# A change to a kernel

A Trainium2 kernel in raw Bass for eight cores. Each change is traced through the code before it is run; then its result is given, and at the end why.

## The inputs

From the reference program:

~~~python
D_MODEL = 1024
BATCH = 4
SEQ = 4096
DEPTH = 1
N_META = 16
CONV_WIDTH = D_MODEL
CONV_KERNEL = 31
POOL_WIDTH = D_MODEL
POOL_WINDOWS = (2, 4, 8, 16)
N_POOL_GROUPS = len(POOL_WINDOWS)
POOL_GROUP_DIM = POOL_WIDTH // N_POOL_GROUPS
N_BRANCHES = 2
D_FF = int(math.ceil(8 * D_MODEL / 3 / 256) * 256)
D_IN = 2 * CONV_WIDTH + POOL_WIDTH + N_BRANCHES * D_MODEL
RMS_EPS = 1e-6
LN_EPS = 1e-5
kernel_name = "hybrid_conv_pool_gated_encoder_block"
def setup_inputs(seed: int = 0) -> dict:
    key = jax.random.key(seed)
    ks = jax.random.split(key, 24)
    f32 = jnp.float32
    L, D = DEPTH, D_MODEL
    def nrm(k, shape, fan_in):
        return jax.random.normal(k, shape, f32) * (fan_in ** -0.5)
    def gain(k, shape):
        return 1.0 + 0.05 * jax.random.normal(k, shape, f32)
    return {
        "x": jax.random.normal(ks[0], (BATCH, SEQ, D), f32),
        "meta_tokens": jax.random.normal(ks[1], (N_META, D), f32),
        "g_mix": gain(ks[2], (L, D)),
        "w_in": nrm(ks[3], (L, D, D_IN), D),
        "b_gate": 0.02 * jax.random.normal(ks[4], (L, N_BRANCHES * D), f32),
        "w_dw": nrm(ks[5], (L, CONV_KERNEL, CONV_WIDTH), CONV_KERNEL),
        "b_dw": 0.02 * jax.random.normal(ks[6], (L, CONV_WIDTH), f32),
        "ln_g": gain(ks[7], (L, CONV_WIDTH)),
        "ln_b": 0.02 * jax.random.normal(ks[8], (L, CONV_WIDTH), f32),
        "w_conv_out": nrm(ks[9], (L, CONV_WIDTH, D), CONV_WIDTH),
        "w_pool": nrm(ks[10], (L, N_POOL_GROUPS, POOL_GROUP_DIM, POOL_GROUP_DIM), POOL_GROUP_DIM),
        "pool_scale": gain(ks[11], (L, POOL_WIDTH)),
        "w_pool_out": nrm(ks[12], (L, POOL_WIDTH, D), POOL_WIDTH),
        "w_o": nrm(ks[13], (L, D, D), D),
        "g_ffn": gain(ks[14], (L, D)),
        "w_ffn_gate": nrm(ks[15], (L, D, D_FF), D),
        "w_ffn_up": nrm(ks[16], (L, D, D_FF), D),
        "w_ffn_down": nrm(ks[17], (L, D_FF, D), D_FF),
        "g_final": gain(ks[18], (D,)),
    }
~~~

## The kernel

This version passes the check below. Parts that the changes do not touch are left out, as marked.

~~~python
import numpy as np
import ml_dtypes
import concourse.bass as bass
import concourse.mybir as mybir
from concourse.bass_utils import run_bass_kernel_spmd
F32 = mybir.dt.float32
BF16 = mybir.dt.bfloat16
ALU = mybir.AluOpType
AF = mybir.ActivationFunctionType
D = 1024
KC = 8
SEQ = 4096
BATCH = 4
NMETA = 16
DFF = 2816
NFC = DFF // 128
NCORES = 8
TOK = 2048
TT = 1024
NT = TOK // TT
NB = 2
HALO = 16
HALF = (TOK + 2 * HALO) // 2
HW = 528
XROWS = TOK + 2 * HALO
WINS = (2, 4, 8, 16)
RMS_EPS = 1e-6
LN_EPS = 1e-5
RING = 16
UNIT = 1024
REPN = 7 * HW + 524
ROWT = 104
NROW = XROWS // ROWT
BLK = 416
NBLK = XROWS // BLK
PC_BGA, PC_BGB, PC_LNG, PC_LNB, PC_PSC, PC_BDW, PC_EPS = 0, 8, 16, 32, 48, 56, 72
PC_COLS = 73
P1_STEPS = """
v3 v3 p6 v3 x2 v3 x2 v3 x2 k0
v4 x2 v4 x2 v4 p7 v4 x2 k1
v4 x2 v5 x2 v5 x2 v5 x2 p4 k2
v5 x2 v5 x2 v6 x4 p5 k3
v6 x2 v6 x2 v6 x2 v6 x2 k4
v7 v7 p2 x1 v7 x2 k5
v7 x2 v7 x1 k6
p3 x3 c7 x3 S1 e7 p0/ T p0/ S2 x2 S3 x2 n0 n1 p1 n2 n3 x4 M n4 n5 n6 n7
""".split()
NSG = 4
PE_VT = (6, 7)
def schedule():
    st = [("gain",), ("chain", 0, 0), ("chain", 0, 1), ("prod", 0, 0)]
    def row(n):
        if n + 2 < NROW:
            st.append(("chain", 0, n + 2))
        st.append(("ut", 0, n))
        if n + 1 < NROW:
            st.append(("prod", 0, n + 1))
    for n in range(4):
        row(n)
    for b in range(NBLK):
        for c, more in ((0, (4,)), (1, (5,)), (2, (6, 7))):
            st.append(("vg", 0, c, b))
            for d in more:
                if 4 * b + d < NROW:
                    row(4 * b + d)
    st += [("vgdone", 0, c) for c in range(3)] + [("upark", 0)]
    blocks, due = {}, []
    def pools(c, k):
        for _ in range(k):
            b = blocks[c] = blocks.get(c, -1) + 1
            st.append(("pool", 0, c, b))
        if b == NBLK - 1:
            due.extend(("pass", 0, c, half, j) for half in range(2) for j in range(c // 2 + 2))
    for s in P1_STEPS:
        k = int(s[1:2] or 0) if s not in ("T", "M") else 0
        if s[0] == "v":
            b = blocks[s] = blocks.get(s, -1) + 1
            st.append(("vg", 0, k, b))
            if b == NBLK - 1:
                st.append(("vgdone", 0, k))
        elif s[0] == "p":
            pools(k, NBLK if len(s) == 2 else 2 if k not in blocks else 3)
        elif s[0] == "x":
            st.extend(due[:k])
            del due[:k]
        elif s[0] == "k":
            st += [("conv", 0, k, 0), ("conv", 0, k, 1)]
        elif s == "M":
            st += [("merge", 0, g) for g in range(4)]
        else:
            st += [{"c": ("conv", 0, k, 0), "e": ("conv", 0, k, 1), "S": ("S%d" % k, 0), "T": ("stats", 0), "n": ("norm", 0, k)}[s[0]]]
    assert not due
    st.append(("S1", 1))
    pairs = [(c, b) for c in range(KC) for b in range(NB)]
    for i in range(NT):
        st += [("gates", i) + p for p in pairs[:NSG]]
        if i == 0:
            st += [("stats", 1), ("S2", 1), ("S3", 1), ("aload", 0, 0), ("aload", 0, 1), ("spark", 1)]
        st += [("po", i) + p for p in pairs[:2]]
        for n, p in enumerate(pairs):
            st.append(("co", i) + p)
            if n + NSG < 16:
                st.append(("gates", i) + pairs[n + NSG])
            if n + 2 < 16:
                st.append(("po", i) + pairs[n + 2])
            if n == 9:
                st += [("xres", i, t) for t in range(3)]
        for s in range(8):
            st.append(("wo", i, s))
            if s:
                st.append(("vchain", i, s - 1))
            if s:
                st.append(("vprod", i, s - 1))
        st += [("vchain", i, 7), ("wodone", i), ("ffn", i, 0, 0), ("ffn", i, 1, 0), ("vt", i, 6), ("vprod", i, 7), ("vt", i, 7),
               ("ffn", i, 0, 1), ("ffn", i, 1, 1)]
        nxt = i + 1 < NT
        if nxt:
            st += [("uload", i + 1), ("sload", 1), ("dload", 1, 0), ("dload", 1, 1)]
        for f in range(2, NFC):
            st += [("ffn", i, f, 0), ("ffn", i, f, 1)]
            if nxt and f % 2 == 1 and f < 19:
                c = (f - 3) // 2
                st.append(("norm", 1, c))
                if c + 2 < KC:
                    st.append(("dload", 1, c + 2))
# ... lines 126 to 130 left out
STEPS = schedule()
def units_of(st):
    k, a = st[0], st[1:]
    if k == "vg":
        return [f"gate{a[1]}", f"val{a[1]}"]
    if k == "co":
        return [f"co{a[1]}"]
    if k == "wo":
        return [f"wo{c}" for c in range(KC)]
    if k == "ffn":
        return [f"fg{a[1]}", f"fu{a[1]}"]
    if k == "down":
        return [f"fd{a[1]}_{t}" for t in range(NFC // 2)]
    names = {"pool": ("pool",), "conv": ("cw",), "gates": ("gA", "gB"), "merge": ("pw", "qw")}.get(k, ())
    return [f"{n}{a[1]}" for n in names]
# ... lines 146 to 172 left out
GROUPS = [g for st in STEPS for g in groups_of(st)]
G = {key: n for n, (key, _) in enumerate(GROUPS)}
ORD = {}
for _key, _stream in GROUPS:
    ORD[_key] = 1 + sum(s == _stream for _, s in GROUPS[:G[_key]])
SEQ_U = []
FREE = {}
# ... lines 180 to 186 left out
TAKE = {k: li for li, k in enumerate(SEQ_U)}
UNITS = list(dict.fromkeys(n for _, n in SEQ_U))
NU = len(UNITS)
SLOW = {(i, f"fd0_{t}"): (NFC // 2) * i + t + 1 for i in range(NT) for t in range(NFC // 2)}
LAST_USE = {}
for _n, _st in enumerate(STEPS):
    for _u in units_of(_st):
        LAST_USE[_st[1], _u] = _n
NORMS = []
SQUARES = []
# ... lines 197 to 208 left out
NI = {k: n for n, k in enumerate(NORMS)}
SI = {k: n for n, k in enumerate(SQUARES)}
VROWS = [k for k in NORMS if k[0] == "v"]
UB = {k: n % 3 for n, k in enumerate(VROWS)}
BY_PE = {k for k in VROWS if k[2] in PE_VT}
TR = {k: 16 * sum(x not in BY_PE and UB[x] == UB[k] for x in VROWS[:n + 1]) for n, k in enumerate(VROWS)}
VG = [st[1:] for st in STEPS if st[0] == "vg"]
POOLS = list(dict.fromkeys(st[2] for st in STEPS if st[0] == "pool"))
PO_N = {c: n for n, c in enumerate(POOLS)}
PASSES = {c: 2 * sum(x // 2 + 1 for x in POOLS[:n]) for n, c in enumerate(POOLS)}
AT = (0, 1, 2, 0, 1, 0, 1, 0)
AT_N = [sum(AT[x] == AT[c] for x in range(c + 1)) for c in range(KC)]
CV = [st[2:] for st in STEPS if st[0] == "conv"]
SUMS = [cv for cv in CV if cv[0]]
XUSES = (3, 3, 2)
def sg_before(a):
    n = VG.index(a)
    return max(0, n - 1)
def build_nc():
    nc = bass.Bass("TRN2", target_bir_lowering=False)
    xe = nc.dram_tensor("xe", [XROWS, D], F32, kind="ExternalInput")
    wst = nc.dram_tensor("wst", [NU, 128, UNIT], F32, kind="ExternalInput")
    wpt_d = nc.dram_tensor("wpt", [128, 4 * 512], F32, kind="ExternalInput")
    pc_d = nc.dram_tensor("pc", [128, PC_COLS], F32, kind="ExternalInput")
    gb_d = nc.dram_tensor("gb", [128, 3 * D], F32, kind="ExternalInput")
    id_d = nc.dram_tensor("ident", [128, 128], BF16, kind="ExternalInput")
    sel_d = nc.dram_tensor("sel", [128, 128], F32, kind="ExternalInput")
    ic_d = nc.dram_tensor("invc", [128, 32], F32, kind="ExternalInput")
    a_d = nc.dram_tensor("a_scr", [NT * KC, 2, 128, HW], BF16, kind="Internal")
    u_d = nc.dram_tensor("u_scr", [128, KC, NB, 512], BF16, kind="Internal")
    m_d = nc.dram_tensor("m_scr", [KC, 128, NB * 512], BF16, kind="Internal")
    n_d = nc.dram_tensor("n_scr", [NT * KC, 128, 1024], BF16, kind="Internal")
    c_d = nc.dram_tensor("c_scr", [KC, 128, 1024], F32, kind="Internal")
    s_d = nc.dram_tensor("s_scr", [2, 128, 512], F32, kind="Internal")
    gm_d = nc.dram_tensor("gm", [1, D], F32, kind="ExternalInput")
    out_d = nc.dram_tensor("out", [TOK, D], F32, kind="ExternalOutput")
    base0 = (nc.sbuf_base + 63) // 64 * 64
    top = nc.sbuf_top
    def alloc_at(name, shape, dt, off):
        return nc.alloc_sbuf_tensor_at(name, list(shape), dt, offset=off)
    class Area:
        def __init__(self, start, end):
            self.cur = start
            self.end = end
        def get(self, name, shape, dt):
            size = int(np.prod(shape[1:])) * mybir.dt.size(dt)
            off = self.cur
            self.cur += (size + 63) // 64 * 64
            assert self.cur <= self.end, (name, self.cur, self.end)
            return alloc_at(name, shape, dt, off)
        def hole(self, size):
            off = self.cur
            self.cur += size
            assert self.cur <= self.end, (size, self.cur, self.end)
            return Area(off, off + size)
# ... lines 264 to 271 left out
    stats = fix.get("stats", [128, len(NORMS), 4], F32)
# ... lines 273 to 291 left out
    x0 = [alloc_at(f"x0_{s}", [128, D], F32, r_d.cur + 4 * D * s) for s in range(8)]
# ... lines 293 to 298 left out
    rep = [r_rep.get(f"rep{i}", [128, 8 * HW], BF16) for i in range(2)]
# ... lines 300 to 320 left out
    sq = r_s.get("sq", [128, 2, 512], F32)
# ... lines 322 to 324 left out
    mean = r_n.get("mean", [128, 512], F32)
    rstd = r_n.get("rstd", [128, 512], F32)
# ... lines 327 to 334 left out
    psum = [nc.alloc_psum_tensor(f"ps{i}", [128, 512], F32) for i in range(8)]
    def bank(key):
        return psum[G[key] % 8]
    def sem(name):
        return nc.alloc_semaphore(name)
    s_mm, s_dt = sem("s_mm"), sem("s_dt")
    s_ev = {name: sem("s_" + name) for name in dict.fromkeys(x for _, x in GROUPS)}
    s_sq, s_me, s_rs, s_nrm = sem("s_sq"), sem("s_me"), sem("s_rs"), sem("s_nrm")
    s_cq, s_acc, s_sum = sem("s_cq"), sem("s_acc"), sem("s_sum")
    s_pass, s_edge, s_m2T, s_mB = (sem("s_" + x) for x in ("pass", "edge", "m2T", "mB"))
    s_const, s_wps = sem("s_const"), sem("s_wps")
    s_mean, s_root, s_rstd, s_sub, s_mul, s_swish = (sem("s_" + x) for x in ("mean", "root", "rstd", "sub", "mul", "swish"))
    s_mg = sem("s_mg")
    d_sp, d_sl = sem("d_sp"), sem("d_sl")
    d_cp = [sem(f"d_cp{i}") for i in range(2)]
    d_cl = [sem(f"d_cl{i}") for i in range(2)]
    d_gm = sem("d_gm")
# ... lines 352 to 356 left out
    d_x0 = [sem(f"d_x0{i}") for i in range(8)]
    d_out = [sem(f"d_out{i}") for i in range(8)]
    d_as = [[sem(f"d_as{i}{b}") for b in range(3)] for i in range(NT)]
    d_rep = [sem(f"d_rep{i}") for i in range(2)]
    d_n = [[sem(f"d_n{i}{c}") for c in range(KC)] for i in range(NT)]
    d_act = [sem(f"d_act{o}") for o in range(2)]
    d_up, d_ub, d_m2 = sem("d_up"), sem("d_ub"), sem("d_m2")
    d_mp = [sem(f"d_mp{i}") for i in range(2)]
    d_tr = [sem(f"d_tr{i}") for i in range(3)]
    def wt(i, name):
        return ring[TAKE[i, name] % RING]
    def pcc(col, c):
        return pc[:, col + c:col + c + 1]
    def conv_out(c, hf):
        return dB[c % 2] if hf else d_sb[:, c, :, :]
    def ln_in(i, c):
        return (lb[c % 2][:], lbh[c % 2][:]) if i else (d_sb[:, c, :, :], ash[:, c, :, :])
    def added(c, hf):
        return 2 * (SUMS.index((c, hf)) + 1)
    def stat(key):
        n = NI[key]
        return [stats[:, n, k:k + 1] for k in range(4)]
    def norm_rows(key):
        return ROWT if key[0] == "u" else 128
    def tensor_program(e):
        def begin(key):
            g = G[key]
            if g >= 8:
                before, stream = GROUPS[g - 8]
                e.wait_ge(s_ev[stream], ORD[before])
            return psum[g % 8]
        def have(i, name):
            li = TAKE[i, name]
            e.wait_ge(d_w[li % RING], 16 * (li // RING + 1))
            return ring[li % RING]
        def mm8(out, w, rhs_of):
            for k in range(KC):
                m = e.matmul(out, lhsT=w[:, k * 128:(k + 1) * 128], rhs=rhs_of(k), start=(k == 0), stop=(k == KC - 1))
            return m
        u2 = uT[:].rearrange("p k a m -> p k (a m)")
        for st in STEPS:
# ... lines 398 to 410 left out
            elif kind == "vg":
                c, b = st[2], st[3]
                e.wait_ge(s_ev["ut"], 4 * b + 4)
                for name in ("gate", "val"):
                    w = have(i, f"{name}{c}")
                    o = begin((name,) + st[1:])
                    mm8(o[:, 0:BLK], w, lambda k: u2[:, k, b * BLK:(b + 1) * BLK]).then_inc(s_mm, 1)
            elif kind == "gain":
                e.wait_ge(s_const, 2)
                e.wait_ge(d_gm, 16)
                for h in range(2):
# ... lines 422 to 425 left out
                w = have(i, f"pool{c}")
                o = begin(st)
                mm8(o[:, 0:BLK], w, lambda k: u2[:, k, b * BLK:(b + 1) * BLK]).then_inc(s_mm, 1)
            elif kind == "conv":
                c, n = st[2], st[3]
                w = have(i, f"cw{c}")
                e.wait_ge(d_rep[n], 32 * (c + 1))
                for r in range(2):
                    o = begin(("conv", i, c, n, r))
                    for q in range(4):
                        for j in range(4):
                            g = 4 * r + j
                            m = e.matmul(o[32 * j:32 * j + 32, :], lhsT=w[:, (4 * g + q) * 32:(4 * g + q) * 32 + 32],
# ... lines 439 to 509 left out
            elif kind == "down":
                h, q = st[2], st[3]
                if h == 0:
                    e.wait_ge(s_ev["fT"], ORD["fu", i, NFC - 1, q])
                tiles = range(4 * q, 4 * q + 4)
                def part(s, o, t):
                    w = have(i, f"fd{h}_{t}") if q == 0 and s == 0 else wt(i, f"fd{h}_{t}")
                    for j in range(2):
                        m = e.matmul(o[:], lhsT=fT[:, 2 * t + j, s * 128:(s + 1) * 128], rhs=w[:, j * 512:(j + 1) * 512],
                                     start=(t == 0 and j == 0), stop=(t == NFC // 2 - 1 and j == 1))
                    return m
# ... lines 521 to 535 left out
    def scalar_program(e):
        def square(key, src, n, acc, scratch):
            if SI[key] > 0:
                e.wait_ge(s_sq, SI[key])
            e.activation(out=scratch, in_=src, func=AF.Square, scale=1.0 / 32.0, accum_out=acc[0:n, :]).then_inc(s_sq, 1)
        for st in STEPS:
            kind, i = st[0], st[1] if len(st) > 1 else 0
            if kind == "gain":
                for h in range(2):
                    e.wait_ge(s_mm, G["gain", h] + 1)
                    e.activation(out=gb[:, 0, h * 512:(h + 1) * 512], in_=bank(("gain", h))[:], func=AF.Copy).then_inc(s_ev["gain"], 1)
            elif kind == "chain":
                idx = st[2]
                e.wait_ge(d_x0[idx % 8], 16 * (idx // 8 + 1))
                square(("u", i, idx), x0[idx % 8][0:ROWT, :], ROWT, stat(("u", i, idx))[0], sqj0[0:ROWT, :])
            elif kind == "upark":
                e.wait_ge(d_wpt, 16)
                e.wait_ge(d_pc, 16)
                for g in range(4):
                    for ee in range(2):
                        x = e.activation(out=wps[:, g, ee * 256:ee * 256 + 256], in_=wpt[:, g, ee * 256:ee * 256 + 256],
                                         func=AF.Copy, scale=pcc(PC_PSC, 2 * g + ee))
                    x.then_inc(s_wps, 1)
                e.activation(out=hbg[:], in_=pc[:, PC_BGA:PC_BGA + 16], func=AF.Copy, scale=0.5).then_inc(s_wps, 1)
            elif kind == "vchain":
                s = st[2]
                e.wait_ge(s_ev["wo"], ORD["wo", i, s, 1])
                square(("v", i, s), h1[s][:], 128, stat(("v", i, s))[0], sqj[:])
            elif kind in ("ut", "vt"):
                n = norm_rows((kind[0],) + st[1:])
                c0 = st[2] * n
                dst = uT[:].rearrange("p k a m -> p k (a m)") if kind == "ut" else vT
                e.wait_ge(s_mm, G[st] + 1)
                src3 = bank(st).bitcast(BF16)[:].rearrange("p (k c) -> p k c", k=KC)[:, :, 0:n]
                e.activation(out=dst[:, :, c0:c0 + n], in_=src3, func=AF.Copy).then_inc(s_ev[kind], 1)
            elif kind == "vg":
                key = ("gate",) + st[1:]
# ... lines 573 to 575 left out
                e.activation(out=sg[VG.index(st[1:]) % 2][:], in_=bank(key)[:, 0:BLK], func=AF.Tanh,
                             scale=0.5).then_inc(s_ev["sg"], 1)
            elif kind == "pool":
                c, b = st[2], st[3]
# ... lines 580 to 583 left out
                e.wait_ge(s_mm, G[st] + 1)
                e.activation(out=p2[:, b * BLK:(b + 1) * BLK], in_=bank(st)[:, 0:BLK], func=AF.Copy).then_inc(s_ev["psb"], 1)
            elif kind == "conv":
                c, hf = st[2], st[3]
# ... lines 588 to 593 left out
                for r in range(2):
                    key = ("conv", i, c, hf, r)
                    e.wait_ge(s_mm, G[key] + 1)
                    e.activation(out=conv_out(c, hf)[:, r, :], in_=bank(key)[:], func=AF.Identity, bias=pcc(PC_BDW, 2 * c + r),
                                 scale=0.5).then_inc(s_ev["dv"], 1)
                if c == 0:
                    dst = acc_qB if hf else acc_q
# ... lines 601 to 604 left out
                e.wait_ge(s_ev["dv"], ORD["conv", i, c, hf, 1])
                e.activation(out=dst[:], in_=conv_out(c, hf)[:] if hf else conv_out(c, hf), func=AF.Square).then_inc(s_cq, 1)
            elif kind == "merge":
                g = st[2]
                for k2 in range(2):
                    for h in range(2):
                        key = ("merge", i, g, k2, h)
                        e.wait_ge(s_mm, G[key] + 1)
                        e.activation(out=wm[:, 2 * g + k2, h * 512:(h + 1) * 512], in_=bank(key)[:],
                                     func=AF.Copy).then_inc(s_ev["wm"], 1)
            elif kind == "stats":
                key = ("st", i, 0)
                e.wait_ge(s_acc, added(KC - 1, i))
                if i:
                    e.wait_ge(s_mul, KC)
                e.wait_ge(s_mm, G[key] + 1)
                e.activation(out=mean[:], in_=bank(key)[:], func=AF.Copy, scale=1.0 / D).then_inc(s_mean, 1)
                e.activation(out=rstd[:], in_=bank(key)[:], func=AF.Square, scale=1.0 / D).then_inc(s_ev["msq"], 1)
            elif kind == "S2":
                e.wait_ge(s_ev["var"], i + 1)
                e.activation(out=rstd[:], in_=rstd[:], func=AF.Sqrt, bias=pcc(PC_EPS, 0), scale=1.0).then_inc(s_root, 1)
            elif kind == "norm":
                c = st[2]
                e.wait_ge(s_mul, KC * i + c + 1)
                src, dst = ln_in(i, c)
                for r in range(2):
                    e.activation(out=dst[:, r, 0:512], in_=src[:, r, :], func=AF.Silu, bias=pcc(PC_LNB, 2 * c + r),
                                 scale=pcc(PC_LNG, 2 * c + r)).then_inc(s_swish, 1)
            elif kind == "gates":
                c, b = st[2], st[3]
                n = 2 * c + b
                if n == 0:
                    e.wait_ge(s_wps, 5)
                    if i == 0:
                        e.wait_ge(s_ev["aT"], len(VG))
                        for half in range(2):
                            for k in range(2):
                                e.wait_ge(d_as[half][k], 16 * AT.count(k))
                        for k in range(2):
                            e.wait_ge(d_mp[k], 64)
                    else:
                        e.wait_ge(s_ev["fT"], ORD["fu", i - 1, NFC - 1, 1])
                if n >= NSG:
                    e.wait_ge(s_mg, 16 * i + n - NSG + 1)
                for ab in range(2):
                    key = ("g",) + st[1:] + (ab,)
                    e.wait_ge(s_mm, G[key] + 1)
                    e.activation(out=(sgA, sgB)[ab][n % NSG][:], in_=bank(key)[:], func=AF.Tanh,
                                 bias=hbg[:, 8 * ab + c:8 * ab + c + 1], scale=0.5).then_inc(s_ev["gt"], 1)
            elif kind == "ffn":
                key = ("fg",) + st[1:]
# ... lines 656 to 658 left out
                e.wait_ge(s_mm, G[key] + 1)
                e.activation(out=sgf[(n - 1) % 3][:], in_=bank(key)[:], func=AF.Silu).then_inc(s_ev["sgf"], 1)
            elif kind == "down":
                h, q = st[2], st[3]
# ... lines 663 to 665 left out
    def vector_program(e):
        def mean_eps(key):
            n = norm_rows(key)
            ms, rs, me, _ = stat(key)
            e.wait_ge(s_sq, SI[key] + 1)
            e.tensor_scalar(out=me[0:n, :], in0=ms[0:n, :], scalar1=RMS_EPS, scalar2=None, op0=ALU.add).then_inc(s_me, 1)
        def product(key, src, dst, n, g_ap):
            rs = stat(key)[1]
            e.wait_ge(s_rs, NI[key] + 1)
            return e.scalar_tensor_tensor(out=dst, in0=src, scalar=rs[0:n, :], in1=g_ap, op0=ALU.mult, op1=ALU.mult)
        for st in STEPS:
# ... lines 677 to 679 left out
            elif kind == "prod":
                idx = st[2]
                if idx == 0:
                    e.wait_ge(s_ev["gain"], 2)
                e.wait_ge(d_x0[idx % 8], 16 * (idx // 8 + 1))
                if idx >= 4:
                    e.wait_ge(s_mm, G["ut", 0, idx - 4] + 1)
# ... lines 687 to 725 left out
            elif kind == "pass":
# ... lines 727 to 755 left out
                else:
# ... lines 757 to 762 left out
                    if n >= 2:
                        e.wait_ge(d_mp[n % 2], 16 * (n // 2))
                    e.scalar_tensor_tensor(out=mb[n % 2][:], in0=sums, scalar=1.0 / w, in1=psb[:, :, 520:1032],
                                           op0=ALU.mult, op1=ALU.subtract).then_inc(s_edge, 1)
# ... lines 767 to 774 left out
                e.wait_ge(s_acc, added(KC - 1, i))
                for acc in (acc_sB, acc_qB) if i else (acc_s, acc_q):
                    e.tensor_tensor(out=acc[:, 0, :], in0=acc[:, 0, :], in1=acc[:, 1, :], op=ALU.add).then_inc(s_sum, 1)
            elif kind == "S2":
                e.wait_ge(s_ev["msq"], i + 1)
                e.wait_ge(s_mm, G["st", i, 1] + 1)
                e.scalar_tensor_tensor(out=rstd[:], in0=bank(("st", i, 1))[:], scalar=1.0 / D, in1=rstd[:],
                                       op0=ALU.mult, op1=ALU.subtract).then_inc(s_ev["var"], 1)
            elif kind == "S3":
                e.wait_ge(s_root, i + 1)
                e.reciprocal(out=rstd[:], in_=rstd[:]).then_inc(s_rstd, 1)
            elif kind == "norm":
                c = st[2]
                n = KC * i + c + 1
                mn, rs = (meanB, rstdB) if i else (mean, rstd)
                if i:
                    if c == 0:
                        e.wait_ge(d_sl, 32)
                    e.wait_ge(d_cl[c % 2], 16 * (c // 2 + 1))
                elif c == 0:
                    e.wait_ge(s_mean, 1)
                    e.wait_ge(s_rstd, 1)
                    e.wait_ge(s_cq, CV.index((KC - 1, 0)) + 1)
                t = ln_in(i, c)[0]
                e.tensor_tensor(out=t, in0=t, in1=mn[:].unsqueeze(1).to_broadcast([128, 2, 512]), op=ALU.subtract).then_inc(s_sub, 1)
                e.wait_ge(s_sub, n)
                e.tensor_tensor(out=t, in0=t, in1=rs[:].unsqueeze(1).to_broadcast([128, 2, 512]), op=ALU.mult).then_inc(s_mul, 1)
            elif kind == "po":
                n = 2 * st[2] + st[3]
                t = sgB[n % NSG][:]
                e.wait_ge(s_ev["gt"], ORD[("g",) + st[1:] + (1,)])
                e.wait_ge(s_mm, G[st] + 1)
                e.scalar_tensor_tensor(out=t, in0=t, scalar=1.0, in1=bank(st)[:], op0=ALU.add, op1=ALU.mult).then_inc(s_ev["po"], 1)
            elif kind == "co":
                c, b = st[2], st[3]
# ... lines 810 to 813 left out
                e.scalar_tensor_tensor(out=ta, in0=ta, scalar=1.0, in1=bank(st)[:], op0=ALU.add,
                                       op1=ALU.mult).then_inc(s_ev["co"], 1)
                e.wait_ge(s_ev["po"], ORD[("po",) + st[1:]])
                e.wait_ge(s_ev["co"], ORD[st])
                e.tensor_tensor(out=mT[i][:, c, b * 512:(b + 1) * 512], in0=ta, in1=tb, op=ALU.add).then_inc(s_mg, 1)
# ... lines 819 to 829 left out
                    e.wait_ge(s_mm, G[key] + 1)
                    e.scalar_tensor_tensor(out=h1[s][:, hs], in0=bank(key)[:], scalar=0.5, in1=xt[i][s % 3][:, hs],
                                           op0=ALU.mult, op1=ALU.add).then_inc(s_ev["wo"], 1)
            elif kind == "ffn":
                f, b = st[2], st[3]
                key = ("fu",) + st[1:]
                e.wait_ge(s_ev["sgf"], ORD[("fg",) + st[1:]])
                e.wait_ge(s_mm, G[key] + 1)
                e.tensor_tensor(out=fT[:, f, b * 512:(b + 1) * 512], in0=bank(key)[:], in1=sgf[(ORD[key] - 1) % 3][:],
                                op=ALU.mult).then_inc(s_ev["fT"], 1)
            elif kind == "down":
                h, q = st[2], st[3]
                tiles = range(4 * q, 4 * q + 4)
                def add(s):
                    ho = h1[s][:, h * 512:(h + 1) * 512]
                    key = ("down", i, h, s)
                    if h == 0:
                        e.wait_ge(s_sq, SI["v", i, s] + 1)
                        e.wait_ge(s_nrm, NI["v", i, s] + 1)
                    e.wait_ge(s_mm, G[key] + 1)
                    e.tensor_tensor(out=ho, in0=bank(key)[:], in1=ho, op=ALU.add).then_inc(s_ev["dn"], 1)
                def both(s):
                    ms, _, me, mt = stat(("f", i, s))
                    e.wait_ge(s_sq, SI["f", i, s, 1] + 1)
                    e.scalar_tensor_tensor(out=me, in0=ms, scalar=RMS_EPS, in1=mt, op0=ALU.add, op1=ALU.add).then_inc(s_me, 1)
                def last(s):
                    if i == 0 and s == 0:
                        e.wait_ge(d_gb[2], 16)
                    for p in range(2):
                        ho = h1[s][:, p * 512:(p + 1) * 512]
                        x = product(("f", i, s), ho, ho, 128, gb[:, 0, p * 512:(p + 1) * 512])
                        x.then_inc(s_nrm if p else s_fp, 1)
# ... lines 862 to 876 left out
    def gpsimd_program(e):
        todo = [0]
        def weights(k):
            for li in range(todo[0], min(todo[0] + k, len(SEQ_U))):
                if li >= RING:
                    before = SEQ_U[li - RING]
                    if before in SLOW and not before[1].endswith(f"_{NFC // 2 - 1}"):
                        e.wait_ge(s_dt, SLOW[before] - before[0])
                    else:
                        e.wait_ge(s_mm, FREE[before])
                e.dma_start(out=ring[li % RING][:], in_=wst.ap()[UNITS.index(SEQ_U[li][1])]).then_inc(d_w[li % RING], 16)
            todo[0] = min(todo[0] + k, len(SEQ_U))
        def power(key):
            n = norm_rows(key)
            _, rs, me, _ = stat(key)
            e.wait_ge(s_me, NI[key] + 1)
            e.tensor_tensor(out=rs[0:n, :], in0=me[0:n, :], in1=nhalf[0:n, 0:1], op=ALU.pow).then_inc(s_rs, 1)
        e.memset(ones[:], 1.0).then_inc(s_const, 1)
        e.memset(nhalf[:], -0.5).then_inc(s_const, 1)
        weights(2)
        e.wait_ge(s_const, 2)
        for n, st in enumerate(STEPS):
            kind, i = st[0], st[1] if len(st) > 1 else 0
            if kind == "chain":
                power(("u", i, st[2]))
                if st[2] in (0, 2, 6, 9, 12, 15, 18):
                    weights(2)
            elif kind == "vchain":
                power(("v", i, st[2]))
            elif kind == "down" and st[2] == 1:
                for s in range(4 * st[3], 4 * st[3] + 4):
                    power(("f", i, s))
            weights(sum(LAST_USE[st[1], u] == n for u in units_of(st)))
    def sync_program(e):
        def x_load(idx):
            if idx >= 8:
                e.wait_ge(s_nrm, NI["u", 0, idx - 8] + 1)
            if idx >= 4:
                e.wait_ge(d_x0[(idx - 4) % 8], 16 * ((idx - 4) // 8 + 1))
            r = ROWT * idx
            src = bass.AP(xe, (r // HALF + 2 * (r % HALF)) * D, [[2 * D, ROWT], [1, D]])
            e.dma_start(out=x0[idx % 8][0:ROWT, :], in_=src).then_inc(d_x0[idx % 8], 16)
        def res_load(i, s):
            if s >= 3:
                e.wait_ge(s_ev["wo"], ORD["wo", i, s - 3, 1])
            elif i:
                e.wait_ge(s_mm, G["down", i - 1, 1, 7] + 1)
            else:
                e.wait_ge(s_ev["var"], NT)
            r0 = i * TT + HALO + s // 4 + 256 * (s % 4)
            e.dma_start(out=xt[i][s % 3][:], in_=bass.AP(xe, r0 * D, [[2 * D, 128], [1, D]])).then_inc(d_xt[s % 3], 16)
        def store_a(c):
            e.wait_ge(s_ev["aT"], max(ORD["val", 0, c, b] for b in range(NBLK)))
            for half in range(2):
                e.dma_start(out=a_d.ap()[KC * half + c].rearrange("a p m -> p a m"),
                            in_=aT[AT[c]][:, :, 512 * half:512 * half + HW]).then_inc(d_as[half][AT[c]], 16)
        def load_rep(c, hf):
            if c:
                e.wait_ge(s_mm, G["conv", 0, c - 1, hf, 1] + 1)
            e.wait_ge(d_as[hf][AT[c]], 16 * AT_N[c])
            for a in range(2):
                src = bass.AP(a_d, ((KC * hf + c) * 2 + a) * 128 * HW + 1 - a, [[8 * HW, 16], [1, 4], [1, REPN]])
                e.dma_start(out=rep[hf][64 * a:64 * a + 64, 0:REPN], in_=src).then_inc(d_rep[hf], 16)
        e.dma_start(out=grow[:], in_=gm_d.ap()).then_inc(d_gm, 16)
        x_load(0)
        e.dma_start(out=ident[:], in_=id_d.ap()).then_inc(d_id, 16)
        for idx in range(1, NROW):
            x_load(idx)
        e.dma_start(out=pc[:], in_=pc_d.ap()).then_inc(d_pc, 16)
        e.dma_start(out=wpt[:], in_=wpt_d.ap().rearrange("p (g c) -> p g c", g=4)).then_inc(d_wpt, 16)
        e.dma_start(out=sel[:], in_=sel_d.ap()).then_inc(d_sel, 16)
        e.dma_start(out=invc[:], in_=ic_d.ap().rearrange("p (g o c) -> p g o c", g=4, o=2)).then_inc(d_ic, 16)
        for st in STEPS:
            kind, i = st[0], st[1] if len(st) > 1 else 0
# ... lines 951 to 955 left out
            elif kind == "upark":
                e.wait_ge(s_ev["ut"], NROW)
                e.dma_start(out=u_d.ap(), in_=uT[:, :, :, 520:1032]).then_inc(d_up, 16)
            elif kind == "conv":
                c, hf = st[2], st[3]
                if c + 1 < KC:
                    load_rep(c + 1, hf)
                if hf:
                    e.wait_ge(s_ev["dv"], ORD["conv", i, c, hf, 1])
                    e.dma_start(out=c_d.ap()[c].rearrange("p (r m) -> p r m", r=2), in_=dB[c % 2][:]).then_inc(d_cp[c % 2], 16)
            elif kind == "pass" and st[3] == 1 and st[4] == st[2] // 2 + 1:
                n = PO_N[st[2]]
                e.wait_ge(s_mB, n + 1)
                e.dma_start(out=m_d.ap()[st[2]], in_=mb[n % 2][:].rearrange("p o m -> p (o m)")).then_inc(d_mp[n % 2], 16)
            elif kind == "norm":
                c = st[2]
                e.wait_ge(s_swish, 2 * (KC * i + c + 1))
                e.dma_start(out=n_d.ap()[KC * i + c].rearrange("p (r m) -> p r m", r=2),
                            in_=ln_in(i, c)[1][:, :, 0:512]).then_inc(d_n[i][c], 16)
            elif kind == "spark":
                e.wait_ge(s_mean, 2)
                e.dma_start(out=s_d.ap()[0], in_=mean[:]).then_inc(d_sp, 16)
                e.wait_ge(s_rstd, 2)
                e.dma_start(out=s_d.ap()[1], in_=rstd[:]).then_inc(d_sp, 16)
                for k in (1, 2):
                    e.dma_start(out=gb[:, k % 2, :], in_=gb_d.ap()[:, k * D:(k + 1) * D]).then_inc(d_gb[k], 16)
            elif kind == "sload":
                e.wait_ge(s_ev["wo"], ORD["wo", 0, 7, 1])
                e.wait_ge(d_sp, 32)
                e.dma_start(out=meanB[:], in_=s_d.ap()[0]).then_inc(d_sl, 16)
                e.dma_start(out=rstdB[:], in_=s_d.ap()[1]).then_inc(d_sl, 16)
            elif kind == "dload":
                c = st[2]
                if c >= 2:
                    e.wait_ge(d_n[1][c - 2], 16)
                else:
                    e.wait_ge(d_cp[c], 64)
                e.dma_start(out=lb[c % 2][:], in_=c_d.ap()[c].rearrange("p (r m) -> p r m", r=2)).then_inc(d_cl[c % 2], 16)
            elif kind == "aload":
                o = st[2]
# ... lines 996 to 1001 left out
                for c in range(KC):
                    e.wait_ge(d_n[i][c], 16)
                    src = bass.AP(n_d, (KC * i + c) * 131072 + 16384 * o, [[512, 32], [32768, 4], [1, 512]])
                    e.dma_start(out=actT[i][:, c, o, :], in_=src).then_inc(d_act[o], 16)
            elif kind == "uload":
                e.wait_ge(s_mm, G["wo", i - 1, 7, 1] + 1)
                e.wait_ge(d_up, 16)
                e.dma_start(out=uB[:], in_=u_d.ap()).then_inc(d_ub, 16)
            elif kind == "mload":
                e.wait_ge(s_mm, G["fu", i - 1, NFC - 1, 1] + 1)
                for k in range(2):
                    e.wait_ge(d_mp[k], 64)
                e.dma_start(out=m2T[:].rearrange("p c o m -> p c (o m)"), in_=m_d.ap().rearrange("c p n -> p c n")).then_inc(d_m2, 16)
            elif kind == "xres":
                res_load(i, st[2])
# ... lines 1017 to 1039 left out
def _weight_units(inputs):
    f32 = np.float32
    def sl(w, c0):
        return np.asarray(w, f32)[0][:, c0:c0 + 128].reshape(KC, 128, 128).transpose(1, 0, 2).reshape(128, UNIT)
# ... lines 1044 to 1046 left out
    wst = np.zeros((NU, 128, UNIT), f32)
    for n, name in enumerate(UNITS):
        key = name.rstrip("0123456789")
# ... lines 1050 to 1054 left out
        idx = int(name[len(key):])
        if key in ("pw", "qw"):
# ... lines 1057 to 1060 left out
        elif key == "cw":
# ... lines 1062 to 1066 left out
                    for q in range(4):
                        for o in range(2):
                            k = 2 * (4 * q + sh) + (2 - a) - o - 1
                            if 0 <= k < 31:
                                for g in range(8):
                                    m[a, ch, sh, g, q, o, ch] = taps[k, :, g]
            wst[n] = m.reshape(128, UNIT)
        else:
            w, c0 = where[key]
            wst[n] = sl(inputs[w], c0 + 128 * idx)
    return wst
def _host_inputs(inputs):
    f32 = np.float32
    x = np.asarray(inputs["x"], f32)
    meta = np.asarray(inputs["meta_tokens"], f32)
    def fm(v):
        return np.ascontiguousarray(np.asarray(v, f32).reshape(KC, 128).T)
# ... lines 1084 to 1100 left out
    T = SEQ + NMETA
    shared = {"wst": _weight_units(inputs), "gm": np.ascontiguousarray(gb[0:1, 0:D]), "pc": pc, "gb": gb, "ident": ident, "sel": sel.reshape(128, 128),
              "wpt": np.ascontiguousarray(wpt)}
    maps = []
    for core in range(NCORES):
        b, half = core // 2, core % 2
        xe = np.zeros((XROWS, D), f32)
# ... lines 1108 to 1125 left out
_NC_CACHE = {}
def kernel(**inputs):
    maps = _host_inputs(inputs)
    if "nc" not in _NC_CACHE:
        _NC_CACHE["nc"] = build_nc()
    nc = _NC_CACHE["nc"]
    res = run_bass_kernel_spmd(nc, maps, core_ids=list(range(NCORES)))
    out = np.empty((BATCH, SEQ, D), np.float32)
    for core in range(NCORES):
        b, half = core // 2, core % 2
        out[b, half * TOK:(half + 1) * TOK] = res.results[core]["out"]
    return out
~~~

## The check

Each version is built for the chip and then run in the instruction-level simulator with its race detector on. The run must end, and the outputs must be finite and agree with the reference within bounds. A version can fail by a data race, a semaphore race, a deadlock, NaN or inf, wrong values, a read of memory that it has not written, or a refusal by the build. The simulator fills memory that was never written with NaN and refuses most reads of bytes that still belong to an earlier tile.

## Change 1, to the kernel above

~~~diff
--- before.py
+++ after.py
@@ -36,34 +36,38 @@
 PC_BGA, PC_BGB, PC_LNG, PC_LNB, PC_PSC, PC_BDW, PC_EPS = 0, 8, 16, 32, 48, 56, 72
 PC_COLS = 73
 P1_STEPS = """
-v3 v3 p6 v3 x2 v3 x2 v3 x2 k0
-v4 x2 v4 x2 v4 p7 v4 x2 k1
-v4 x2 v5 x2 v5 x2 v5 x2 p4 k2
-v5 x2 v5 x2 v6 x4 p5 k3
-v6 x2 v6 x2 v6 x2 v6 x2 k4
-v7 v7 p2 x1 v7 x2 k5
-v7 x2 v7 x1 k6
-p3 x3 c7 x3 S1 e7 p0/ T p0/ S2 x2 S3 x2 n0 n1 p1 n2 n3 x4 M n4 n5 n6 n7
+v3 v3 y p6 v3 x2 v3 x2 v3 x2 k0
+v4 x2 v4 x2 y v4 p7 v4 x2 k1
+v4 x2 v5 x2 y v5 x2 v5 x2 p4 k2
+v5 x2 v5 x2 y v6 x4 p5 k3
+v6 x2 v6 x2 y v6 x2 v6 x2 k4
+v7 v7 p2 x1 y v7 x2 k5
+v7 x2 y v7 x1 k6
+p3 y x3 c7 S1 x3 e7 p0/ T p0/ Z1 S2 S3 Z Z2 n0 n1 M n2 n3 x4 g0 g1 g2 n4 n5 p1 n6 n7 Z3 x4
 """.split()
 NSG = 4
 PE_VT = (6, 7)
 def schedule():
-    st = [("gain",), ("chain", 0, 0), ("chain", 0, 1), ("prod", 0, 0)]
+    st = [("gain",), ("chain", 0, 0), ("chain", 0, 1), ("chain", 0, 2), ("prod", 0, 0), ("prod", 0, 1)]
     def row(n):
+        if n + 3 < NROW:
+            st.append(("chain", 0, n + 3))
+        st.append(("ut", 0, n))
         if n + 2 < NROW:
-            st.append(("chain", 0, n + 2))
-        st.append(("ut", 0, n))
-        if n + 1 < NROW:
-            st.append(("prod", 0, n + 1))
+            st.append(("prod", 0, n + 2))
     for n in range(4):
         row(n)
     for b in range(NBLK):
-        for c, more in ((0, (4,)), (1, (5,)), (2, (6, 7))):
+        for c, more in ((0, (4, 5)), (1, (6, 7)), (2, ())):
             st.append(("vg", 0, c, b))
+            if b == NBLK - 1:
+                st.append(("vgdone", 0, c))
             for d in more:
                 if 4 * b + d < NROW:
                     row(4 * b + d)
-    st += [("vgdone", 0, c) for c in range(3)] + [("upark", 0)]
+    st.append(("maps", 0))
+    pairs = [(c, b) for c in range(KC) for b in range(NB)]
+    copies = [(c, hf) for c in range(KC) for hf in range(2)]
     blocks, due = {}, []
     def pools(c, k):
         for _ in range(k):
@@ -72,7 +76,7 @@
         if b == NBLK - 1:
             due.extend(("pass", 0, c, half, j) for half in range(2) for j in range(c // 2 + 2))
     for s in P1_STEPS:
-        k = int(s[1:2] or 0) if s not in ("T", "M") else 0
+        k = int(s[1:2] or 0)
         if s[0] == "v":
             b = blocks[s] = blocks.get(s, -1) + 1
             st.append(("vg", 0, k, b))
@@ -83,26 +87,29 @@
         elif s[0] == "x":
             st.extend(due[:k])
             del due[:k]
+        elif s == "y":
+            st += [("copy", 0) + copies.pop(0) for _ in range(2)]
+        elif s[0] == "Z":
+            st.append((f"S{k}" if k else "stats", 1))
+        elif s[0] == "g":
+            st.append(("gates", 0) + pairs[k])
         elif s[0] == "k":
             st += [("conv", 0, k, 0), ("conv", 0, k, 1)]
         elif s == "M":
             st += [("merge", 0, g) for g in range(4)]
         else:
             st += [{"c": ("conv", 0, k, 0), "e": ("conv", 0, k, 1), "S": ("S%d" % k, 0), "T": ("stats", 0), "n": ("norm", 0, k)}[s[0]]]
-    assert not due
-    st.append(("S1", 1))
-    pairs = [(c, b) for c in range(KC) for b in range(NB)]
+    assert not due and not copies
     for i in range(NT):
-        st += [("gates", i) + p for p in pairs[:NSG]]
+        st += [("gates", i) + p for p in pairs[(0 if i else 3):NSG]]
         if i == 0:
-            st += [("stats", 1), ("S2", 1), ("S3", 1), ("aload", 0, 0), ("aload", 0, 1), ("spark", 1)]
-        st += [("po", i) + p for p in pairs[:2]]
+            st += [("aload", 0, 0), ("aload", 0, 1), ("spark", 1), ("upark", 0)]
+        st += [("po", i) + p for p in pairs[:NSG]]
         for n, p in enumerate(pairs):
             st.append(("co", i) + p)
             if n + NSG < 16:
                 st.append(("gates", i) + pairs[n + NSG])
-            if n + 2 < 16:
-                st.append(("po", i) + pairs[n + 2])
+                st.append(("po", i) + pairs[n + NSG])
             if n == 9:
                 st += [("xres", i, t) for t in range(3)]
         for s in range(8):
@@ -111,12 +118,12 @@
                 st.append(("vchain", i, s - 1))
             if s:
                 st.append(("vprod", i, s - 1))
-        st += [("vchain", i, 7), ("wodone", i), ("ffn", i, 0, 0), ("ffn", i, 1, 0), ("vt", i, 6), ("vprod", i, 7), ("vt", i, 7),
-               ("ffn", i, 0, 1), ("ffn", i, 1, 1)]
+        st += [("vchain", i, 7), ("vprod", i, 7), ("wodone", i), ("ffn", i, 0, 0), ("vt", i, 6), ("ffn", i, 1, 0), ("vt", i, 7),
+               ("ffn", i, 2, 0), ("ffn", i, 0, 1), ("ffn", i, 1, 1), ("ffn", i, 2, 1)]
         nxt = i + 1 < NT
         if nxt:
             st += [("uload", i + 1), ("sload", 1), ("dload", 1, 0), ("dload", 1, 1)]
-        for f in range(2, NFC):
+        for f in range(3, NFC):
             st += [("ffn", i, f, 0), ("ffn", i, f, 1)]
             if nxt and f % 2 == 1 and f < 19:
                 c = (f - 3) // 2
@@ -342,6 +349,7 @@
     s_sq, s_me, s_rs, s_nrm = sem("s_sq"), sem("s_me"), sem("s_rs"), sem("s_nrm")
     s_cq, s_acc, s_sum = sem("s_cq"), sem("s_acc"), sem("s_sum")
     s_pass, s_edge, s_m2T, s_mB = (sem("s_" + x) for x in ("pass", "edge", "m2T", "mB"))
+    s_cpy = sem("s_cpy")
     s_const, s_wps = sem("s_const"), sem("s_wps")
     s_mean, s_root, s_rstd, s_sub, s_mul, s_swish = (sem("s_" + x) for x in ("mean", "root", "rstd", "sub", "mul", "swish"))
     s_mg = sem("s_mg")
@@ -429,7 +437,7 @@
             elif kind == "conv":
                 c, n = st[2], st[3]
                 w = have(i, f"cw{c}")
-                e.wait_ge(d_rep[n], 32 * (c + 1))
+                e.wait_ge(s_cpy, CV.index((c, n)) + 1)
                 for r in range(2):
                     o = begin(("conv", i, c, n, r))
                     for q in range(4):
@@ -548,7 +556,7 @@
                 idx = st[2]
                 e.wait_ge(d_x0[idx % 8], 16 * (idx // 8 + 1))
                 square(("u", i, idx), x0[idx % 8][0:ROWT, :], ROWT, stat(("u", i, idx))[0], sqj0[0:ROWT, :])
-            elif kind == "upark":
+            elif kind == "maps":
                 e.wait_ge(d_wpt, 16)
                 e.wait_ge(d_pc, 16)
                 for g in range(4):
@@ -557,6 +565,10 @@
                                          func=AF.Copy, scale=pcc(PC_PSC, 2 * g + ee))
                     x.then_inc(s_wps, 1)
                 e.activation(out=hbg[:], in_=pc[:, PC_BGA:PC_BGA + 16], func=AF.Copy, scale=0.5).then_inc(s_wps, 1)
+            elif kind == "copy":
+                c, hf = st[2], st[3]
+                e.wait_ge(d_rep[hf], 32 * (c + 1))
+                e.activation(out=rep[hf][64:128, 0:REPN], in_=rep[hf][0:64, 2:REPN + 2], func=AF.Copy).then_inc(s_cpy, 1)
             elif kind == "vchain":
                 s = st[2]
                 e.wait_ge(s_ev["wo"], ORD["wo", i, s, 1])
@@ -615,14 +627,14 @@
             elif kind == "stats":
                 key = ("st", i, 0)
                 e.wait_ge(s_acc, added(KC - 1, i))
-                if i:
-                    e.wait_ge(s_mul, KC)
                 e.wait_ge(s_mm, G[key] + 1)
-                e.activation(out=mean[:], in_=bank(key)[:], func=AF.Copy, scale=1.0 / D).then_inc(s_mean, 1)
-                e.activation(out=rstd[:], in_=bank(key)[:], func=AF.Square, scale=1.0 / D).then_inc(s_ev["msq"], 1)
+                mn, rs = (sq[:, 0, :], sq[:, 1, :]) if i else (mean[:], rstd[:])
+                e.activation(out=mn, in_=bank(key)[:], func=AF.Copy, scale=1.0 / D).then_inc(s_mean, 1)
+                e.activation(out=rs, in_=bank(key)[:], func=AF.Square, scale=1.0 / D).then_inc(s_ev["msq"], 1)
             elif kind == "S2":
                 e.wait_ge(s_ev["var"], i + 1)
-                e.activation(out=rstd[:], in_=rstd[:], func=AF.Sqrt, bias=pcc(PC_EPS, 0), scale=1.0).then_inc(s_root, 1)
+                rs = sq[:, 1, :] if i else rstd[:]
+                e.activation(out=rs, in_=rs, func=AF.Sqrt, bias=pcc(PC_EPS, 0), scale=1.0).then_inc(s_root, 1)
             elif kind == "norm":
                 c = st[2]
                 e.wait_ge(s_mul, KC * i + c + 1)
@@ -778,11 +790,13 @@
             elif kind == "S2":
                 e.wait_ge(s_ev["msq"], i + 1)
                 e.wait_ge(s_mm, G["st", i, 1] + 1)
-                e.scalar_tensor_tensor(out=rstd[:], in0=bank(("st", i, 1))[:], scalar=1.0 / D, in1=rstd[:],
+                rs = sq[:, 1, :] if i else rstd[:]
+                e.scalar_tensor_tensor(out=rs, in0=bank(("st", i, 1))[:], scalar=1.0 / D, in1=rs,
                                        op0=ALU.mult, op1=ALU.subtract).then_inc(s_ev["var"], 1)
             elif kind == "S3":
                 e.wait_ge(s_root, i + 1)
-                e.reciprocal(out=rstd[:], in_=rstd[:]).then_inc(s_rstd, 1)
+                rs = sq[:, 1, :] if i else rstd[:]
+                e.reciprocal(out=rs, in_=rs).then_inc(s_rstd, 1)
             elif kind == "norm":
                 c = st[2]
                 n = KC * i + c + 1
@@ -833,6 +847,8 @@
             elif kind == "ffn":
                 f, b = st[2], st[3]
                 key = ("fu",) + st[1:]
+                if i == 0 and f == 0 and b == 0:
+                    e.wait_ge(d_up, 16)
                 e.wait_ge(s_ev["sgf"], ORD[("fg",) + st[1:]])
                 e.wait_ge(s_mm, G[key] + 1)
                 e.tensor_tensor(out=fT[:, f, b * 512:(b + 1) * 512], in0=bank(key)[:], in1=sgf[(ORD[key] - 1) % 3][:],
@@ -893,20 +909,22 @@
             e.tensor_tensor(out=rs[0:n, :], in0=me[0:n, :], in1=nhalf[0:n, 0:1], op=ALU.pow).then_inc(s_rs, 1)
         e.memset(ones[:], 1.0).then_inc(s_const, 1)
         e.memset(nhalf[:], -0.5).then_inc(s_const, 1)
+        e.wait_ge(s_const, 2)
+        e.wait_ge(d_x0[1], 16)
         weights(2)
-        e.wait_ge(s_const, 2)
         for n, st in enumerate(STEPS):
             kind, i = st[0], st[1] if len(st) > 1 else 0
             if kind == "chain":
                 power(("u", i, st[2]))
-                if st[2] in (0, 2, 6, 9, 12, 15, 18):
+                if st[2] in (1, 3, 6, 8, 10, 12, 14):
                     weights(2)
             elif kind == "vchain":
                 power(("v", i, st[2]))
             elif kind == "down" and st[2] == 1:
                 for s in range(4 * st[3], 4 * st[3] + 4):
                     power(("f", i, s))
-            weights(sum(LAST_USE[st[1], u] == n for u in units_of(st)))
+            while RING <= todo[0] < len(SEQ_U) and LAST_USE[SEQ_U[todo[0] - RING]] <= n:
+                weights(1)
     def sync_program(e):
         def x_load(idx):
             if idx >= 8:
@@ -914,15 +932,16 @@
             if idx >= 4:
                 e.wait_ge(d_x0[(idx - 4) % 8], 16 * ((idx - 4) // 8 + 1))
             r = ROWT * idx
-            src = bass.AP(xe, (r // HALF + 2 * (r % HALF)) * D, [[2 * D, ROWT], [1, D]])
-            e.dma_start(out=x0[idx % 8][0:ROWT, :], in_=src).then_inc(d_x0[idx % 8], 16)
+            src = bass.AP(xe, (r // HALF + 2 * (r % HALF)) * D, [[2 * D, ROWT], [512, 2], [1, 512]])
+            dst = x0[idx % 8][0:ROWT, :].rearrange("p (h n) -> p h n", h=2)
+            e.dma_start(out=dst, in_=src).then_inc(d_x0[idx % 8], 16)
         def res_load(i, s):
             if s >= 3:
                 e.wait_ge(s_ev["wo"], ORD["wo", i, s - 3, 1])
             elif i:
                 e.wait_ge(s_mm, G["down", i - 1, 1, 7] + 1)
             else:
-                e.wait_ge(s_ev["var"], NT)
+                e.wait_ge(d_sp, 32)
             r0 = i * TT + HALO + s // 4 + 256 * (s % 4)
             e.dma_start(out=xt[i][s % 3][:], in_=bass.AP(xe, r0 * D, [[2 * D, 128], [1, D]])).then_inc(d_xt[s % 3], 16)
         def store_a(c):
@@ -935,8 +954,8 @@
                 e.wait_ge(s_mm, G["conv", 0, c - 1, hf, 1] + 1)
             e.wait_ge(d_as[hf][AT[c]], 16 * AT_N[c])
             for a in range(2):
-                src = bass.AP(a_d, ((KC * hf + c) * 2 + a) * 128 * HW + 1 - a, [[8 * HW, 16], [1, 4], [1, REPN]])
-                e.dma_start(out=rep[hf][64 * a:64 * a + 64, 0:REPN], in_=src).then_inc(d_rep[hf], 16)
+                src = bass.AP(a_d, ((KC * hf + c) * 2 + a) * 128 * HW + 1 - a, [[1, 2], [8 * HW, 16], [1, REPN + 2]])
+                e.dma_start(out=rep[hf][32 * a:32 * a + 32, 0:REPN + 2], in_=src).then_inc(d_rep[hf], 16)
         e.dma_start(out=grow[:], in_=gm_d.ap()).then_inc(d_gm, 16)
         x_load(0)
         e.dma_start(out=ident[:], in_=id_d.ap()).then_inc(d_id, 16)
@@ -974,9 +993,9 @@
                             in_=ln_in(i, c)[1][:, :, 0:512]).then_inc(d_n[i][c], 16)
             elif kind == "spark":
                 e.wait_ge(s_mean, 2)
-                e.dma_start(out=s_d.ap()[0], in_=mean[:]).then_inc(d_sp, 16)
+                e.dma_start(out=s_d.ap()[0], in_=sq[:, 0, :]).then_inc(d_sp, 16)
                 e.wait_ge(s_rstd, 2)
-                e.dma_start(out=s_d.ap()[1], in_=rstd[:]).then_inc(d_sp, 16)
+                e.dma_start(out=s_d.ap()[1], in_=sq[:, 1, :]).then_inc(d_sp, 16)
                 for k in (1, 2):
                     e.dma_start(out=gb[:, k % 2, :], in_=gb_d.ap()[:, k * D:(k + 1) * D]).then_inc(d_gb[k], 16)
             elif kind == "sload":
@@ -1070,7 +1089,7 @@
                             if 0 <= k < 31:
                                 for g in range(8):
                                     m[a, ch, sh, g, q, o, ch] = taps[k, :, g]
-            wst[n] = m.reshape(128, UNIT)
+            wst[n] = m.reshape(2, 16, 2, 2, UNIT).transpose(2, 0, 3, 1, 4).reshape(128, UNIT)
         else:
             w, c0 = where[key]
             wst[n] = sl(inputs[w], c0 + 128 * idx)
~~~

### Trace

1. The hunks, in diff order.
- Schedule text: adds `y`, `Z`, `Z1`–`Z3` and `g0`–`g2` tokens; moves `p1`, the `x` tokens and `M`.
- `schedule`: `chain` and `prod` run one row further ahead; rows are regrouped; `vgdone` moves into the last block; `maps` takes over from `upark` in phase one, and `upark` moves after `spark`; `po` is issued with its `gates`; the ffn head covers f = 0..2.
- `s_cpy` is new; the PE conv waits on it instead of `d_rep`.
- Scalar: `copy` writes `rep[hf][64:128]`; `stats` and `S2` for i=1 use `sq`. Vector `S2` and `S3` do the same, and ffn waits on `d_up`.
- GpSimd: weight issue points and a `while` loop.
- Sync: x load shape, `d_sp` wait in `res_load`, `load_rep` fills 64 rows, `spark` stores `sq`.
- Host: `cw` partition permutation.

2. Row schedule. With `NROW` = 2080/104 = 20, rows 0–3 come first, and blocks b=0..3 then add 4b+4..4b+7. The PE waits for `ut` at `4 * b + 4`: 4 at b=0, 12 at b=2, 20 at b=4. Each block's rows precede it (16–19 are issued within b=3). A product for idx ≥ 4 waits for the PE's `ut` idx-4, which was issued earlier. Nothing is stuck here.

3. Do the new `rep` reads stay in bounds? `REPN` = 7·528+524 = 4220, so a load fills columns 0..4221 of 4224. The highest source index for a=0 is 1+1+15·4224+4221 = 67583, while 128·528 = 67584. The copy reads columns 2..4221, all loaded by the DMA. Bounds hold.

4. Do the taps match the rows? Load a, shift s, channel ch lands on row 32a+16s+ch; the copy puts shift s+2 on row 64+32a+16s+ch. The host reshapes (a, ch, sh_hi, sh_lo) and transposes to (sh_hi, a, sh_lo, ch), which gives row 64·sh_hi+32a+16·sh_lo+ch. The two agree.

5. Ordering of `rep`. Copies are popped as (0,0),(0,1),…,(7,1); eight `y` tokens take all 16. `CV` has the same order, so conv (c,n) waits for its own copy: count 1 for (0,0), 8 for (3,1), 16 for (7,1). Each copy waits `d_rep[hf]` at `32 * (c + 1)`, that is 32 at c=0 and 256 at c=7, the full count of two loads per c. `load_rep(c+1)` waits for conv c's matmuls, which had waited for copy c, so both readers are finished. The copy is SBUF to SBUF on ScalarE, with one start partition for input and one for output. The hazard is covered.

6. `sq` for i=1. `e.wait_ge(s_acc, added(KC - 1, i))` makes the last addition precede the writes; `d_sp` 32 makes both stores precede the `xt` load. The chain stats → `var` → `root` → `s_rstd` 2 is waited on by each consumer. Memory placement of `sq`, `uT`, `fT` and `vT` is left out, so aliasing with the delayed `upark` cannot be settled from the page.

7. Does moving `gates` ahead of `p1` keep gate 0's waits reachable? The last text line runs `... n2 n3 x4 g0 g1 g2 n4 n5 p1 n6 n7 Z3 x4`. `g0` is `("gates", 0, 0, 0)`, so n = 2·0+0 = 0 and i = 0. ScalarE then executes the unchanged lines:
`for k in range(2): e.wait_ge(d_mp[k], 64)`.
Also `e.wait_ge(s_ev["aT"], len(VG))` needs 40 value blocks; those all precede it.

8. Who brings `d_mp` to 64? The sync line in the last `pass` of a pool: `e.dma_start(out=m_d.ap()[st[2]], in_=mb[n % 2]...).then_inc(d_mp[n % 2], 16)`, with n = `PO_N`. First appearances give the pool order 6,7,4,5,2,3,0,1, so n = 0..7 in that order. `d_mp[0]` collects n = 0,2,4,6 (pools 6,4,2,0) and `d_mp[1]` collects n = 1,3,5,7 (pools 7,5,3,1). Each needs all four stores for 64. With three, `d_mp[1]` stands at 48.

9. Which passes precede `g0`? Pool 3 has 2·(1+2) = 6 passes; the two `x3` tokens emit them. `p0/` emits 2 and then 3 blocks, which makes 4 passes due; the `x4` before `g0` emits those. Token `p1`, with all five blocks, comes after `g0`, and its 2·(0+2) = 4 passes are the last `x4`. The n = 7 store therefore stands after `g0`.

10. Can another engine run ahead and supply that store? On the sync queue, the steps between `g0` and that store include `norm` 4, which executes `e.wait_ge(s_swish, 2 * (KC * i + c + 1))`, namely `s_swish` ≥ 10. By then ScalarE has done n0–n3, two increments each: 8. The next two come from ScalarE's own `norm` 4, behind `g0` in its program. Sync is thus held by ScalarE. Independently, pool 1 is evacuated by ScalarE's `e.activation(out=p2..., in_=bank(st)...)`, also behind `g0`. Each engine runs its own stream, and the Trainium skill says the ScalarE queue is strict FIFO, so nothing behind the wait can overtake it. ScalarE waits for `d_mp[1]` = 64, and sync waits for ScalarE. The cycle closes.

11. Did the earlier text avoid this? There `p1` and the final `x4` came before `M` and the gates, so all eight stores preceded gate 0. The diff moved `g0` and left its `d_mp` waits unchanged. A left-out increment of `d_mp` would have to exist to change this; the printed store already accounts for 4·16 per semaphore, which is exactly the 64 that gates and `mload` both expect.

12. Remaining places, briefly. The GpSimd start has 2 + 7·2 = 16 = `RING` loads, and the `while` begins after that with last uses that are already past. `x_load`'s new pattern covers the same 1024 columns as two 512-wide pieces. The scalar `maps` step still gives `s_wps` its five increments.

13. Weighing. The copy, host and `sq` changes trace as consistent; the unseen aliasing around `upark` is only a possibility and lies after gate 0. The gate 0 wait is certain on every schedule: `d_mp[1]` stops at 48, and ScalarE and sync hold each other. The forecast is a hang at the first `gates` step.

Verdict before the run: it deadlocks (chance of passing: 3 in 100).

### Result

The version deadlocked.

~~~text
DeadlockException: Deadlock detected!
simulate(): machine quiescent with 5 timeline(s) still parked — deadlock:
  Core 0: ACT waits for SP, SP waits for ACT.
  Core 0: ACT is stuck at I-7058 (EventSemaphore, just before kernel.py:664): d_mp1 (Sem220) is 48 and must be >= 64. SP I-9949 (DMACopy, kernel.py:988) would add 16, but comes 9 instructions after I-9940, where SP is stuck.
  Core 0: SP is stuck at I-9940 (EventSemaphore, just before kernel.py:992): s_swish (Sem138) is 8 and must be >= 10. ACT I-7072 (Activation, kernel.py:643) would add 1, but comes 14 instructions after I-7058, where ACT is stuck; 23 more instructions would add to it.
  Core 0: PE is stuck at I-2273 (EventSemaphore, just before kernel.py:402): s_gt (Sem111) is 0 and must be >= 1. ACT I-7060 (Activation, kernel.py:664) would add 1, but comes 2 instructions after I-7058, where ACT is stuck; 63 more instructions would add to it.
  Core 0: PL is stuck at I-9338 (EventSemaphore, just before kernel.py:903): s_mm (Sem100) is 197 and must be >= 202. PE I-2281 (Matmult, kernel.py:402) would add 1, but comes 8 instructions after I-2273, where PE is stuck; 368 more instructions would add to it.
  Core 0: DVE is stuck at I-8212 (EventSemaphore, just before kernel.py:760): s_psb (Sem106) is 35 and must be >= 40. ACT I-7080 (Activation, kernel.py:597) would add 1, but comes 22 instructions after I-7058, where ACT is stuck; 4 more instructions would add to it.
~~~

## Trying a fix

Steps 7 to 10 found this fault. ACT is at gate 0's wait for d_mp1 (Sem220), 48 against 64; SP is at norm 4's wait for s_swish (Sem138), 8 against 10, ahead of the fourth d_mp1 store. PE, PL and DVE are stuck behind them.

~~~diff
--- before.py
+++ after.py
@@ -44,5 +44,5 @@
 v7 v7 p2 x1 y v7 x2 k5
 v7 x2 y v7 x1 k6
-p3 y x3 c7 S1 x3 e7 p0/ T p0/ Z1 S2 S3 Z Z2 n0 n1 M n2 n3 x4 g0 g1 g2 n4 n5 p1 n6 n7 Z3 x4
+p3 y x3 c7 S1 x3 e7 p0/ T p0/ Z1 S2 S3 Z Z2 n0 n1 M n2 n3 x4 n4 n5 p1 n6 n7 Z3 x4 g0 g1 g2
 """.split()
 NSG = 4
~~~

Before g0, ScalarE now issues norms 4 to 7 and pool 1's five copies, Vector its last four passes, and sync the n = 7 store; both d_mp counts can reach 64. The waits that guard the gate buffers stay, and pairs 0 to 3 keep their order. No semaphore total or space changes. The remaining risk is a hidden second fault: left-out placements around the early merge, sq and the late upark, some of whose effects lie beyond the stop. Chance of passing: 77 in 100.

The patched version passed the check.

The run confirms that the deadlock is gone and that no second fault shows in the simulator; the patched version was not run on a chip. The patch cures the fault but adds more order than needed: no printed wait of gate 0 asks for norms 4 to 7. It gives up gates 0 to 2 ahead of norms 4 to 7 and pool 1. Gate 0's `d_mp` waits are the other side of the cycle, but the lines that place the buffers are left out, so this page does not show whether they could be moved or loosened.

## Why change 1 failed

The deciding rule is from the code: each engine runs its program in order, and a wait blocks what follows it. The Trainium skill's page on PSUM agrees that the ScalarE queue is strict FIFO. Before the change, `p1` and the final `x4` stood ahead of every gate, and so did norms 4 to 7. On a chip the same waits would hold each other (not run).

The trace in hindsight. The forecast before the run was right. Steps 7 to 10 decided it and hold, and so does step 11's reading of the earlier text, with all eight stores before gate 0.

Left-out lines: step 6 could not settle where `sq`, `uT`, `fT` and `vT` lie. The deadlock does not settle that doubt; the patched version's pass does so for the simulator only. Step 11 named a possible unseen increment of `d_mp`; the count in the message excludes one up to the stall.

To carry over. When steps are moved earlier in a schedule shared by several engines, list the waits that the moved step carries, and check that every increment they need can be reached on its own queue without anything that the moved step's engine does only after those waits. A queue may wait for that engine, as long as what it waits for comes ahead of the moved step.
